# A change to a kernel

A Trainium2 kernel in raw Bass. Each change is traced through the code before it is run; then its result is given, and at the end why.

## The inputs

From the reference program:

~~~python
D_MODEL = 1024
BATCH = 1
SEQ = 256
DEPTH = 2
POOL_WINDOWS = (2, 4, 8, 16)
POOL_GROUP = 128
POOL_WIDTH = POOL_GROUP * len(POOL_WINDOWS)
ATTN_HEADS = 8
HEAD_DIM = 64
ATTN_WIDTH = ATTN_HEADS * HEAD_DIM
MOBA_BLOCK = 256
MOBA_TOPK = 3
Q_CHUNK = 64
RNN_BLOCKS = 10
RNN_BLOCK = 128
RNN_WIDTH = RNN_BLOCKS * RNN_BLOCK
RNN_CONV = 4
RG_C = 8.0
D_FF = 2816
FFN_CONV = 3
EPS = 1e-6
NEG_INF = -1e30
N_EVEN = (DEPTH + 1) // 2
N_ODD = DEPTH // 2
PLE_DIM = 256
Q_BLOCK = 128
MLA_HEADS = 8
MLA_Q_RANK = 256
MLA_KV_RANK = 128
MLA_NOPE = 64
MLA_ROPE = 32
MLA_V = 64
ROPE_THETA = 10000.0
DIFF_HEADS = 4
DIFF_QK = 64
DIFF_V = 128
WIN_HEADS = 8
WIN_KV_HEADS = 2
WIN_GROUP = WIN_HEADS // WIN_KV_HEADS
WIN_HEAD_DIM = 64
WINDOW = 128
N_ALIBI = DIFF_HEADS + WIN_HEADS
N_BRANCH = 3
BRANCH_WIDTH = 512
CONV_WIDTH = 3
IN_COLS = sum(IN_SPLITS)
_drawn_inputs = setup_inputs
def setup_inputs(seed=0):
    out = dict(first_inputs(seed))
    for name, value in second_inputs(seed + 1).items():
        if name != "x":
            out[name + "_2"] = value
    return out
def setup_inputs(seed=0):
    import zlib
    import numpy as np
    out = dict(_drawn_inputs(seed))
    spreads = {}
    factors = {'pa_q_gain': 4.505,
     'pa_k_gain': 4.939,
     'rg_b_a': 8.0,
     'rg_b_x': 8.0,
     'ffn_conv_b': 3.988,
     'g_q_lora_2': 8.0,
     'g_kv_lora_2': 8.0,
     'g_mla_q_2': 8.0,
     'g_mla_k_2': 8.0,
     'g_diff_q_2': 3.311,
     'g_diff_k_2': 3.445,
     'lam_q1_2': 9.197,
     'lam_q2_2': 8.0,
     'lam_k2_2': 5.05,
     'g_diff_out_2': 3.131,
     'g_win_q_2': 8.0,
     'g_win_k_2': 8.0,
     'conv_b_2': 5.702,
     'g_ple_2': 2.692,
     'g_ple_in_2': 7.198}
    for name, (base, spread) in spreads.items():
        noise = np.random.default_rng([zlib.crc32(name.encode()), seed]).standard_normal(out[name].shape)
        drawn = base * np.exp(spread * noise) if base else spread * noise
        out[name] = jnp.asarray(drawn.astype(out[name].dtype))
    for name, factor in factors.items():
        out[name] = (out[name] * factor).astype(out[name].dtype)
    return out
~~~

## The kernel

This version passes the check below. Parts that the changes do not touch are left out, as marked.

~~~python
from contextlib import ExitStack
import concourse.bass as bass
from concourse import mybir
ALU = mybir.AluOpType
ACT = mybir.ActivationFunctionType
AX = mybir.AxisListType
F32 = mybir.dt.float32
F32R = mybir.dt.float32r
I32 = mybir.dt.int32
P = 128
S = 256
D = 1024
DT = D // P
# ... lines 14 to 37 left out
def kind(stage):
    return stage.rstrip("01") if stage != "pa" else "pa"
def unit_bases():
    at, out = 0, {}
# ... lines 42 to 55 left out
    at, out = 0, {}
# ... lines 57 to 60 left out
def build(nc, W, XT, CON, CON0, VEC, PW, RW, PE_T, POSR, POSC, LAM, OUT, stages=STAGES):
# ... lines 62 to 65 left out
    with ExitStack() as ctx:
# ... lines 67 to 70 left out
        bank = [ctx.enter_context(nc.psum_tensor(f"bank{i}", [P, 512], F32)) for i in range(8)]
        raw = sb("raw", [P, NRAW, UW])
        w_hi = sb("w_hi", [P, NW, UW], F32R)
        esink = sb("esink", [P, 8, 2])
        w_lo = sb("w_lo", [P, NW, UW], F32R)
        x = sb("x", [P, DT, S])
        hf = sb("hf", [P, DT, S])
        sq = sb("sq", [P, DT, S])
        crs = sb("crs", [P, 3, S])
# ... lines 80 to 90 left out
        qk = sb("qk", [P, 25, S])
        val = sb("val", [P, 9 * S])
        lg = sb("lg", [P, 2, 512])
        pt = sb("pt", [P, 2, 512])
# ... lines 95 to 99 left out
        sums = sb("sums", [P, 24, 2])
        nsink = small[:, 1:9]
        rec = sb("rec", [P, 4, 2])
        dtmp = crs[:, 0].rearrange("p (a n) -> p a n", a=2)
# ... lines 104 to 107 left out
        hr = (crs[:, 0], crs[:, 1], lg[:, 1, 0:S])
# ... lines 109 to 119 left out
        def c_(name):
            a, w = con_at[name]
            return con[:, a:a + w]
# ... lines 123 to 127 left out
        names = """con_in gain_in vec_in pos_in pa_in pool_in rg_in pe_in out_done
            setup geo_trig geo_ready lam_exp rgc_act rgc_ready
            pick_in spread_in mask_in picked hi_done lo_done w_used
            x_up sq_ready sq_sum st_done rms_done rinv_done hhi_done h_ready scaled
            acc_done br_up mg_up ple_ev h2hi h2_ready
# ... lines 133 to 138 stand in the diff
            emb_ev est_sum est_done erms pehi pe_ready
            first_hi first_lo second_hi second_lo
            act_chain dve_chain pool_chain""".split()
        sems = {n: sem(n) for n in names}
# ... lines 143 to 145 left out
        def plus(c, i, k):
            return c if i is None else i * k + c
# ... lines 148 to 165 left out
        hys = [s for s in used if kind(s) == "hy"]
        atts = [s for s in used if kind(s) in ("pa", "hy")]
        ffs = [s for s in used if kind(s) in ("ffn", "hf")]
        ffs_hf = [s for s in used if kind(s) == "hf"]
        causals = [s for s in used if kind(s) == "ffn"]
        ples = [s for s in used if kind(s) == "ple"]
        def ff_base(s):
            return B[s] + (kind(s) == "hf")
        def stored(n):
            if "pa" in used and B["pa"] <= n < B["pa"] + UNITS["pa"]:
                return first + B["pa"] + PA_ORDER[n - B["pa"]]
            for a in ffs:
                u = n - ff_base(a)
                if kind(a) == "hf" and -1 <= u <= 32:
# ... lines 180 to 184 left out
            if "rg" in used and B["rg"] <= n < B["rg"] + UNITS["rg"]:
                return first + B["rg"] + RG_STORED.index(RG_ORDER[n - B["rg"]])
            for a in hys:
# ... lines 188 to 190 left out
        def scaled_before(s):
            return sum(SCALED[kind(a)] for a in used[:used.index(s)])
# ... lines 193 to 196 left out
        def parts_late(s, step):
            return kind(s) == "hf" or step == FF_STEPS - 1
        LAST = {"pa": [11], "ffn": [32], "rg": [14], "hf": [0, 33], "hy": [26, 28, 30, 34], "ple": [3]}
        gemms = [(s, j) for s in used for j in range(len(LAST[kind(s)]))]
        def ples_of(s):
            return ffs_hf.index(s)
        def acc_ready(eng, s, j, b):
            if b < 3:
                eng.wait_ge(sems["acc_done"], 3 * gemms.index((s, j)) + b + 1)
            else:
                eng.wait_ge(sems["w_used"], B[s] + LAST[kind(s)][j] + 1)
        def acc_free(eng, s, j, b):
            i = gemms.index((s, j))
            if i:
                ps, pj = gemms[i - 1]
                if kind(s) == "hf" and j:
# ... lines 213 to 215 left out
                elif kind(ps) == "hy" and pj < 3:
                    eng.wait_ge(sems["br_up"], 12 * hys.index(ps) + 4 * pj + b + 1)
                elif kind(ps) == "ple":
                    eng.wait_ge(sems["ple_ev"], 4 * ples.index(ps) + b + 1)
                else:
# ... lines 221 to 227 stand in the diff
            return slice(qt * S, (qt + 1) * S)
        def turned(s, qt, kt):
            at = P * (qt + kt) if kind(s) == "pa" else kt * S + qt * P
            return slice(at, at + P)
        def tiles_of(s, qt):
            return range(qt + 1) if kind(s) == "pa" else range(2)
        def total(s, what):
            n = 0
            for a in atts:
                if a == s:
                    break
                n += PLAN[kind(a)][what]
            return n
        def spread_bank(s, k):
# ... lines 242 to 245 left out
            return bank[2 + (total(s, "pairs") + k) % 4]
        def group_turns(s):
            return 4 if kind(s) == "pa" else 10
        def group_of(s, e):
            return bank[e % 4] if e < group_turns(s) else bank[(total(s, "groups") + e) % 2]
        def group_ready(eng, s, e):
# ... lines 252 to 254 left out
            elif e in (7, 8, 10, 11, 12):
                eng.wait_ge(sems["grp_done"], total(s, "parts") + {7: 1, 8: 2, 10: 3, 11: 4, 12: 5}[e])
            else:
                eng.wait_ge(sems["w_used"], ub + {9: 7, 13: 8, 14: 9, 15: 10, 16: 11, 17: 12}.get(e, e - 5) + 1)
        def scale_no(s, e):
            es = [0, 1, 2, 3] if kind(s) == "pa" else [0, 1, 2, 3, 4, 5, 6, 14, 15]
            return scaled_before(s) + es.index(e) + 1 if e in es else None
        def att_maps(s):
            out = []
            if kind(s) == "pa":
                for h in range(8):
                    p = 64 * (h % 2)
                    out.append(dict(q=[(h // 2, p, 64)], k=[(4 + h // 2, p, 64)], dist="causal", slope=2.0 ** -(h + 1),
                                    v=("pa", h), g=h // 4, slot=h % 4, w=64, sink=None, col=h))
                return out
            al = [2.0 ** (-8.0 * (i + 1) / 12) for i in range(12)]
            for h, m in ((0, 0), (1, 0), (0, 1), (1, 1), (2, 0), (3, 0), (2, 1), (3, 1)):
                t, p = 2 * m + h // 2, 64 * (h % 2)
                out.append(dict(q=[(t, p, 64)], k=[(4 + t, p, 64)], dist="plain", slope=al[8 + h],
                                v=("diff", h), g=h, slot=m, w=128, sink=None, col=2 * h + m))
# ... lines 275 to 286 stand in the diff
            o, w = {"pa": ((h // 4) * 512 + kt * 256 + (h % 4) * 64, 64),
                    "diff": ((h // 2) * 512 + kt * 256 + (h % 2) * 128, 128),
                    "mla": (1024 + kt * 512 + h * 64, 64), "win": (2048 + kt * 128 + h * 64, 64)}[which]
            return val[:, o:o + w]
        def ended(s, i):
            ms = att_maps(s)
# ... lines 293 to 299 stand in the diff
            return both[::-1] if kind(s) == "pa" else both
        def use_no(s, what):
            n = total(s, "maps") + total(s, "opairs")
            for i in range(PLAN[kind(s)]["maps"] + 1):
                for u in uses(s, i):
# ... lines 305 to 310 stand in the diff
            return pair(hf, p) if p < 4 else pair(qk, p - 4)
        cq = ot[:].rearrange("p a (b n) -> p (a b) n", b=2)
        block = ctx.enter_context(nc.Block())
        @block.sync
        def _(sp):
# ... lines 316 to 329 left out
            for n in range(NRAW, N_UNITS):
                sp.wait_ge(sems["lo_done"], n - NRAW + 1)
                sp.dma_start(raw[:, n % NRAW], W[stored(n)]).then_inc(raw_in[n % NRAW], 16)
                if n == NRAW:
                    for g in range(4):
                        rows = slice(32 * g, 32 * g + 32)
# ... lines 336 to 340 left out
                elif n == NRAW + 1:
# ... lines 342 to 344 left out
                elif n == NRAW + 2:
                    sp.dma_start(posr, POSR.broadcast_to([P, S])).then_inc(sems["pos_in"], 16)
                    sp.dma_start(posc, POSC).then_inc(sems["pos_in"], 16)
                    sp.dma_start(lamv, LAM.broadcast_to([P, 8 * 64])).then_inc(sems["pos_in"], 16)
# ... lines 349 to 356 left out
        def _(act):
            state = {"split": 2}
            link = Chain(act, "act_chain")
            def split(n0, i=None):
# ... lines 361 to 363 left out
                nc.scalar.activation(w_hi[:, n0 % NW], raw[:, n0 % NRAW], ACT.Copy).then_inc(sems["hi_done"], 1)
# ... lines 365 to 382 left out
            def norm(s, between=None):
# ... lines 384 to 389 left out
                else:
                    nc.scalar.activation(odr[:, 0, 0:1], eps, ACT.Copy)
                    act.wait_ge(first_in, 16)
                    nc.scalar.activation(w_hi[:, 0, 0:UW // 2], raw[:, 0, 0:UW // 2], ACT.Copy).then_inc(sems["first_hi"], 1)
# ... lines 394 to 397 left out
                    nc.scalar.activation(w_hi[:, 0, UW // 2:], raw[:, 0, UW // 2:], ACT.Copy).then_inc(sems["hi_done"], 1)
# ... lines 399 to 401 left out
                    nc.scalar.activation(w_hi[:, 1, 0:UW // 2], raw[:, 1, 0:UW // 2], ACT.Copy).then_inc(sems["second_hi"], 1)
                    act.wait_ge(raw_in[1], 16)
                    nc.scalar.activation(w_hi[:, 1, UW // 2:], raw[:, 1, UW // 2:], ACT.Copy).then_inc(sems["hi_done"], 1)
# ... lines 405 to 417 left out
            def ffn(s):
# ... lines 419 to 421 left out
                T = qk[:, 0:4, :]
# ... lines 423 to 428 left out
                def step(s0, i=None):
# ... lines 430 to 463 left out
                    nc.scalar.activation(pair(y_hi[:, y_slot(s0)], 0), pair(qk, 3), ACT.Copy).then_inc(sems["yhi"], 1)
# ... lines 465 to 490 left out
            def evacuate(s, e, dst, square=None, src=slice(0, 512)):
# ... lines 492 to 501 left out
                if square is not None:
                    last = nc.scalar.activation(square, b[:, src], ACT.Square)
                last.then_inc(sems["in_ev"], 1)
            def token_values(s, e, o, src=0, w=256):
# ... lines 506 to 508 left out
                for kt in range(2):
                    last = nc.scalar.activation(val[:, o + kt * w:o + (kt + 1) * w], b[:, src + kt * w:src + (kt + 1) * w],
                                                ACT.Copy, scale=rinv_t[:, S + kt:S + kt + 1])
                return last
            def set_slot(s, k):
                q = total(s, "pairs") + k
# ... lines 515 to 517 left out
            def set_root(s, j, dim, count):
                act.wait_ge(sems["hst_mm"], total(s, "pairs") + count)
                half = slice((j == 2) * S, (j == 2) * S + S)
                nc.scalar.activation(hr[j], bank[6][:, half], ACT.Sqrt, bias=eps, scale=1.0 / dim)\
                    .then_inc(sems["hroot"], 1)
            def turn(s, u):
                n = use_no(s, u)
                act.wait_ge(sems["pt_done"], n + 1)
                src = bank[6 + n % 2][:]
                if u[0] == "map":
                    w = 3 * P if kind(s) == "pa" else 4 * P
                    nc.scalar.activation(pt[:, u[1] % 2, 0:w], src[:, 0:w], ACT.Copy).then_inc(sems["pt_ev"], 1)
                elif kind(s) == "hy" and u[1] < 2:
                    nc.scalar.activation(ot_tiles(s, u[1]), src, ACT.Copy, scale=v_(f"g_dout{s[-1]}"))\
                        .then_inc(sems["pt_ev"], 1)
                else:
                    nc.scalar.activation(ot_tiles(s, u[1]), src, ACT.Copy).then_inc(sems["pt_ev"], 1)
            def softmax(s, i):
                m, n = att_maps(s)[i], total(s, "maps") + i
                act.wait_ge(sems["lp_done"], n + 1)
                for qt in range(2):
                    p = lg[:, i % 2, q_keys(s, qt)]
                    if m["dist"]:
                        src, sc = p, -1.0
                    else:
                        src, sc = bank[4 + i % 2][:, qt * S:(qt + 1) * S], 1.0
                    if m["sink"] is not None:
                        h = m["sink"]
                        nc.scalar.activation(esink[:, h, qt:qt + 1], v_(f"sink{s[-1]}", h), ACT.Exp,
                                             bias=nm[:, i, qt:qt + 1])
                    last = nc.scalar.activation(p, src, ACT.Exp, bias=nm[:, i, qt:qt + 1], scale=sc,
                                                accum_out=sums[:, m["col"], qt:qt + 1])
# ... lines 550 to 561 stand in the diff
                    if kind(s) == "hy" and i == n - 2:
                        branch_input(s, 0)
                        branch_input(s, 1)
# ... lines 565 to 570 stand in the diff
                                turn(s, u)
                    if i < n and not early and (i or kind(s) == "pa"):
                        softmax(s, i)
                    if kind(s) == "pa" and i == 7:
                        pooled(s, 0)
                    if kind(s) == "hy" and i == 9:
                        act.wait_ge(sems["od_ss"], hys.index(s) + 1)
                        nc.scalar.activation(odr[:], odss[:], ACT.Sqrt, bias=eps, scale=1.0 / 128)\
                            .then_inc(sems["od_root"], 1)
                    if kind(s) == "pa" and i == 5:
                        turn(s, ("pair", 0))
                        act.wait_ge(sems["pt_ev"], use_no(s, ("pair", 0)) + 1)
                        act.wait_ge(sems["w_used"], B[s] + 8)
                        to_h(s, hf, 2)
                    held = (9, n - 1) if kind(s) == "hy" else (5,)
# ... lines 586 to 589 left out
            def to_h(s, src, j):
                nc.scalar.activation(pair(h_hi, j), pair(src, j), ACT.Copy).then_inc(sems["h2hi"], 1)
            def pooled(s, j):
                act.wait_ge(sems["vec_in"], 16)
                act.wait_ge(sems["pm_done"], j + 1)
                for t in range(2):
                    last = nc.scalar.activation(hf[:, 2 * j + t], bank[4 + j][:, t * S:(t + 1) * S], ACT.Copy,
# ... lines 597 to 599 left out
                to_h(s, hf, j)
            def pa(s):
# ... lines 602 to 616 left out
                turn(s, ("pair", 1))
                act.wait_ge(sems["pt_ev"], use_no(s, ("pair", 1)) + 1)
# ... lines 619 to 626 left out
            def rg(s):
# ... lines 628 to 630 left out
                def scaled(u):
                    act.wait_ge(sems["scaled"], c0 + RG_SCALED.index(u) + 1)
# ... lines 633 to 647 left out
                for k in range(RG_STEPS):
                    hb = lambda t, c: rgh[:, 16 * k + 8 * t + c:16 * k + 8 * t + c + 1]
                    col = lambda v, t: v[:, 2 * k + t:2 * k + t + 1]
# ... lines 651 to 686 left out
            def hy(s):
# ... lines 688 to 693 left out
                for e in (2, 3, 4, 5):
                    after(ub + e)
                    if e == 3:
                        act.wait_ge(sems["cst_done"], 2 * L + 2)
                        for j, (dim, w) in enumerate(((256, 0), (128, 1))):
                            nc.scalar.activation(crs[:, j], bank[6][:, j * S:(j + 1) * S], ACT.Sqrt, bias=eps,
# ... lines 700 to 702 left out
                nc.scalar.activation(y_hi[:, 0].rearrange("p a n -> p (a n)"), ot[:, 0], ACT.Copy)
                nc.scalar.activation(y_hi[:, 1, 0], ot[:, 1, 0:S], ACT.Copy).then_inc(sems["chi"], 1)
# ... lines 705 to 725 left out
                b = bank[(total(s, "groups") + 15) % 2]
                nc.scalar.activation(qk[:, 12], b[:, 0:S], ACT.Copy)
# ... lines 728 to 733 left out
                after(ub + 12)
                attention(s, {2 * j + 1: ub + 13 + j for j in range(12)})
                act.dma_start(val[:, 0:512], PE_T[int(c)]).then_inc(sems["pe_in"], 16)
                act.wait_ge(sems["in_ev"], total(s, "groups") + 30)
                for b in range(3):
                    g = wide[:, 8 * b:8 * b + 8].rearrange("p a n -> p (a n)")
                    nc.scalar.activation(g, g, ACT.Sigmoid).then_inc(sems["sig_done"], 1)
# ... lines 741 to 747 stand in the diff
                for j in range(4):
                    act.wait_ge(sems["mg_up"], 4 * L + j + 1)
                    to_h(s, sq, j)
                after(ub + 30)
                act.wait_ge(sems["pe_in"], 16 * (L + 1))
                nc.scalar.activation(y_hi[:, 1].rearrange("p a n -> p (a n)"), val[:, 0:512], ACT.Copy).then_inc(sems["pehi"], 1)
                for n in range(31, 34):
                    after(ub + n)
            def ple(s):
                L, ub = ples.index(s), B[s]
                norm(s)
                after(ub + 1)
                i = used.index(s) + 1
                for b in range(4):
                    act.wait_ge(sems["scaled"], scaled_before(s) + b + 1)
                    nc.scalar.activation(pair(wide, 8 + b), bank[b][:], ACT.Sigmoid).then_inc(sems["ple_ev"], 1)
                    if i < len(used):
                        if b == 1:
                            after(ub + 2)
                        elif b == 2:
# ... lines 768 to 770 left out
            def hf_(s):
                L = ples_of(s)
                def embedding():
                    for b in range(4):
                        acc_ready(act, s, 0, b)
                        for t in range(2):
                            nc.scalar.activation(wide[:, 2 * b + t], bank[b][:, t * S:(t + 1) * S], ACT.Copy,
# ... lines 778 to 781 left out
                nc.scalar.activation(crs[:, 1], bank[3][:, 0:S], ACT.Sqrt, bias=eps, scale=1.0 / D).then_inc(sems["erms"], 1)
                ffn(s)
            act.wait_ge(sems["setup"], 1)
            for s in used:
# ... lines 786 to 791 left out
                else:
                    {"pa": pa, "rg": rg, "hy": hy, "hf": hf_, "ple": ple}[k](s)
        @block.vector
        def _(dve):
# ... lines 796 to 821 left out
            def norm(s, between=None):
# ... lines 823 to 844 left out
                V.tensor_tensor(sq[:, 0], sq[:, 0], sq[:, 1], ALU.add).then_inc(sems["sq_sum"], 1)
# ... lines 846 to 851 left out
                V.reciprocal(rinv_t[:, 0:w], rinv_t[:, 0:w]).then_inc(sems["rinv_done"], 1)
# ... lines 853 to 860 left out
            def evacuate(s, e, dst):
                group_ready(dve, s, e)
                z = group_of(s, e)[:].rearrange("p (a n) -> p a n", a=2)
                V.tensor_tensor(dst, z, rinv.unsqueeze(1).broadcast_to([P, 2, S]), ALU.mult).then_inc(sems["in_ev"], 1)
# ... lines 865 to 870 left out
            def update(s, j):
                for b in range(4):
                    acc_ready(dve, s, j, b)
                    V.tensor_tensor(pair(x, b), pair(x, b), bank[b][:], ALU.add).then_inc(sems["x_up"], 1)
                    onward(s, b)
            def embedding(s):
# ... lines 877 to 880 left out
                V.tensor_tensor(wide[:, 8], wide[:, 8], wide[:, 9], ALU.add).then_inc(sems["est_sum"], 1)
            def ffn(s):
# ... lines 883 to 885 left out
                T = qk[:, 0:4, :]
# ... lines 887 to 968 left out
            def geometry(part):
                A, K = geo[:, 2], geo[:, 3]
                if part == 0:
# ... lines 972 to 981 left out
                    V.tensor_reduce(lamt[:, 0:4], lamp, AX.X, ALU.add).then_inc(sems["lam_exp"], 1)
# ... lines 983 to 990 left out
                else:
                    V.tensor_tensor(c_("win_mask"), c_("win_mask"), pair(geo, 0), ALU.add)
            def cosines():
                dve.wait_ge(sems["geo_trig"], 2)
                link(V.tensor_tensor(half_sin, half_sin, half_sin, ALU.mult))
                V.tensor_scalar(geo[:, 2], half_sin, -2.0, 1.0, ALU.mult, ALU.add).then_inc(sems["geo_ready"], 1)
                dve.wait_ge(sems["geo_ready"], 1)
                dve.wait_ge(sems["lam_exp"], 2)
                for a in range(2):
                    link(V.tensor_tensor(lamt[:, 8 + a:9 + a], lamt[:, 4 + 2 * a:5 + 2 * a], lamt[:, 5 + 2 * a:6 + 2 * a],
                                         ALU.subtract))
                    link(V.tensor_scalar(lamt[:, 8 + a:9 + a], lamt[:, 8 + a:9 + a], LAM0[a], None, ALU.add))
            def set_scale(s, j):
                dve.wait_ge(sems["hroot"], total(s, "sets") + j + 1)
                V.reciprocal(hr[j], hr[j]).then_inc(sems["hr_ready"], 1)
            def head_norm(s, k, tiles, gains):
                q = total(s, "pairs") + k
# ... lines 1008 to 1012 left out
            def logits(s, i):
                m, n = att_maps(s)[i], total(s, "maps") + i
                dve.wait_ge(sems["s_done"], n + 1)
                src = bank[4 + i % 2]
                if m["dist"]:
                    if i >= 2:
                        dve.wait_ge(sems["pt_done"], use_no(s, ("map", i - 2)) + 1)
                    w = 3 * P if m["dist"] == "causal" else 4 * P
                    d = {"causal": pa_con[:, 0:w], "win": c_("win_mask"),
# ... lines 1022 to 1024 left out
                    if m["dist"] == "causal":
                        for qt in range(2):
                            red = V.tensor_reduce(nm[:, i, qt:qt + 1], lg[:, i % 2, q_keys(s, qt)], AX.X, ALU.min)
                    else:
                        red = V.tensor_reduce(nm[:, i], lg[:, i % 2].rearrange("p (a n) -> p a n", a=2), AX.X, ALU.min)
                    if m["sink"] is not None:
                        link(red)
                        red = V.tensor_scalar(nm[:, i], nm[:, i], nsink[:, m["sink"]:m["sink"] + 1], None, ALU.min)
                else:
                    red = V.tensor_reduce(nm[:, i], src[:].rearrange("p (a n) -> p a n", a=2), AX.X, ALU.max, negate=True)
                red.then_inc(sems["lp_done"], 1)
            def outputs(s, g):
                K, ms = kind(s), att_maps(s)
# ... lines 1038 to 1053 stand in the diff
                        last = V.tensor_tensor(dst[:, q], src[:, q], rec[:, 0:4, q].unsqueeze(2).broadcast_to([P, 4, 64]),
                                               ALU.mult)
                    last.then_inc(sems["o_ev"], 1)
                    return
                h, L = g, hys.index(s)
                link(V.tensor_scalar(rec[:, 1], rec[:, 1], lamt[:, 8 + int(s[-1]):9 + int(s[-1])], None, ALU.mult))
                for q in range(2):
                    last = V.tensor_scalar(dtmp[:, q], O[:, q * S + 128:q * S + 256], rec[:, 1, q:q + 1], None, ALU.mult)
                link(last)
                od = ot[:, h // 2].rearrange("p (q h d) -> p q h d", q=2, h=2)[:, :, h % 2]
                for q in range(2):
                    last = V.scalar_tensor_tensor(out=od[:, q], in0=O[:, q * S:q * S + 128], scalar=rec[:, 0, q:q + 1],
                                                  in1=dtmp[:, q], op0=ALU.mult, op1=ALU.subtract)
                last.then_inc(sems["od_free"], 1)
                dve.wait_ge(sems["od_free"], 4 * L + h + 1)
                for q in range(2):
                    link(V.tensor_tensor(dtmp[:, q], od[:, q], od[:, q], ALU.mult))
# ... lines 1071 to 1076 stand in the diff
                    .then_inc(sems["h2_ready"], 1)
            def attention(s, fillers):
                n = PLAN[kind(s)]["maps"]
                logits(s, 0)
                logits(s, 1)
                if kind(s) == "hy":
# ... lines 1083 to 1088 left out
                    pg = lambda t: v_("pa_gain", t)
                    head_norm(s, 2, (2, 3), (pg(2), pg(3)))
                    head_norm(s, 3, (6, 7), (pg(6), pg(7)))
                    after(B[s] + 4)
# ... lines 1093 to 1098 stand in the diff
                        evacuate(s, *fillers[i][1:])
                    if kind(s) == "pa" and i == 5:
                        low_heads(s, 0, 2)
                    if i + 2 < n:
                        logits(s, i + 2)
                    if kind(s) == "hy" and i == 11:
                        L = hys.index(s)
                        dve.wait_ge(sems["od_root"], L + 1)
                        link(V.reciprocal(odr[:], odr[:]))
                        link(V.tensor_scalar(odr[:], odr[:], 1.0 - LAM0[int(s[-1])], None, ALU.mult))
                        for p in range(2):
                            for q in range(2):
                                o = ot[:, p].rearrange("p (q h d) -> p q h d", q=2, h=2)[:, q]
                                last = V.tensor_tensor(o, o, odr[:, 2 * p:2 * p + 2, q].unsqueeze(2)
                                                       .broadcast_to([P, 2, 128]), ALU.mult)
# ... lines 1114 to 1124 stand in the diff
                for e in range(2):
                    scale_group(s, e)
                    after(ub + e)
                dve.wait_ge(sems["vec_in"], 16)
# ... lines 1129 to 1149 left out
            def rg_constants():
                dve.wait_ge(sems["rgc_act"], 2)
                e, ln, u, msk, t = rgt[:, 1], rgt[:, 2], rgt[:, 3], rgt[:, 4], rgt[:, 5]
                link(V.tensor_scalar(u, e, 1.0, -1.0, ALU.add, ALU.add))
                link(V.tensor_scalar(msk, u, 0.0, None, ALU.is_equal))
                link(V.tensor_tensor(u, u, msk, ALU.add))
                link(V.tensor_tensor(ln, ln, msk, ALU.add))
                link(V.reciprocal(u, u))
# ... lines 1158 to 1160 left out
                link(V.tensor_tensor(t, t, ln, ALU.add))
# ... lines 1162 to 1164 left out
            def rg(s):
                norm(s)
                at = lambda u: B[s] + RG_ORDER.index(u)
                def gate(k):
                    dve.wait_ge(sems["w_used"], at(f"g{k}") + 1)
                    g = qk[:, 2:4] if k % 2 == 0 else qk[:, 22:24]
                    V.tensor_tensor(g, bank[4][:].rearrange("p (a n) -> p a n", a=2),
                                    rinv.unsqueeze(1).broadcast_to([P, 2, S]), ALU.mult).then_inc(sems["scaled"], 1)
# ... lines 1173 to 1186 left out
                def gates(k):
# ... lines 1188 to 1194 left out
                    V.scalar_tensor_tensor(out=pair(qk, 6), in0=pair(qk, 6), scalar=1.0, in1=pair(qk, 4),
                                           op0=ALU.add, op1=ALU.mult).then_inc(sems["rm"], 1)
# ... lines 1197 to 1260 left out
            def low_merged(s, j):
                dve.wait_ge(sems["h2hi"], 4 * atts.index(s) + j + 1)
                V.tensor_tensor(pair(h_lo, j), pair(sq, j), pair(h_hi, j).bitcast(F32), ALU.subtract)\
                    .then_inc(sems["h2_ready"], 1)
            def hy(s):
# ... lines 1266 to 1294 left out
                rotate(crs[:, 2:3], 1, bank[7], 2 * L).then_inc(sems["kro_done"], 1)
# ... lines 1296 to 1307 left out
                dve.wait_ge(sems["bc_done"], total(s, "pairs") + 10)
# ... lines 1309 to 1341 left out
            def ple(s):
# ... lines 1343 to 1346 left out
                for b in range(4):
# ... lines 1348 to 1355 left out
                    V.tensor_tensor(pair(x, b), pair(x, b), pair(wide, 8 + b), ALU.add).then_inc(sems["x_up"], 1)
# ... lines 1357 to 1367 left out
        def _(pool):
# ... lines 1369 to 1386 left out
            def pooling(s):
                pool.wait_ge(sems["pa_in"], 32)
                for half in range(2):
                    pool.wait_ge(sems["in_ev"], total(s, "groups") + 6 + half)
# ... lines 1391 to 1434 left out
        def _(pe):
            T = nc.tensor
# ... lines 1437 to 1530 left out
            def ffn(s):
                f, ub, causal = ffs.index(s), ff_base(s), kind(s) == "ffn"
                def step(s0, i=None):
# ... lines 1534 to 1537 left out
                    if s0:
                        unit(a, i)
                        if s0 >= 2:
                            if causal:
                                pe.wait_ge(sems["cvu"], plus(FF_STEPS * causals.index(s) + s0 - 1, i, 2))
# ... lines 1543 to 1578 left out
            def embedding_sum(s):
                pe.wait_ge(sems["est_sum"], ples_of(s) + 1)
                T.matmul(bank[3][:, 0:S], ones, wide[:, 8], start=True, stop=True).then_inc(sems["est_done"], 1)
# ... lines 1582 to 1598 left out
            def set_stat(s, half, k, pairs, group, before=None):
                if group is not None:
                    pe.wait_ge(sems["in_ev"], total(s, "groups") + group + 1)
# ... lines 1602 to 1609 left out
                m.then_inc(sems["hst_mm"], len(pairs))
# ... lines 1611 to 1615 left out
            def broadcast(s, j, k, pairs):
                q = total(s, "pairs") + k
                pe.wait_ge(sems["hr_ready"], total(s, "sets") + j + 1)
                if kind(s) == "hy" and k >= 10:
                    pe.wait_ge(sems["qk_done"], q)
                    pe.wait_ge(sems["rope_done"], hys.index(s) + 1)
                elif q + len(pairs) > 4:
                    pe.wait_ge(sems["qk_done"], q + len(pairs) - 4)
# ... lines 1624 to 1633 left out
            def broadcast_ropes(s, j, k, half):
                q = total(s, "pairs") + k
                pe.wait_ge(sems["hr_ready"], total(s, "sets") + j + 1)
# ... lines 1637 to 1642 left out
            def scores(s, i):
                ms = att_maps(s)
                for j in (i - 2, i - 1):
                    if j >= 0:
                        pe.wait_ge(sems["lp_done" if ms[j]["dist"] else "exp_done"], total(s, "maps") + j + 1)
                if kind(s) == "pa" and i == 4:
                    pe.wait_ge(sems["qk_done"], total(s, "pairs") + 4)
                n = len(ms[i]["q"])
                for qt in range(2):
                    for a in range(n):
                        for m, b in ((ms[i], bank[4]), (ms[i + 1], bank[5])):
                            (tq, p, w), (tk, _, _) = m["q"][a], m["k"][a]
                            keys = q_keys(s, qt)
                            last = T.matmul(b[:, keys], qk[p:p + w, tq, qt * P:(qt + 1) * P],
                                            qk[p:p + w, tk, 0:keys.stop - keys.start], start=a == 0, stop=a == n - 1)
                            if qt and a == n - 1:
                                last.then_inc(sems["s_done"], 1)
            def transposed(s, u):
                n = use_no(s, u)
                if n >= 2:
                    pe.wait_ge(sems["pt_ev"], n - 1)
                b = bank[6 + n % 2]
                if u[0] == "map":
                    pe.wait_ge(sems["exp_done"], total(s, "maps") + u[1] + 1)
                    src = lg[:, u[1] % 2]
                else:
                    pe.wait_ge(sems["o_ev"], total(s, "opairs") + u[1] + 1)
                    src = ot[:, u[1] % 2]
                for qt in range(2):
                    for kt in range(2):
                        if u[0] == "map":
                            if kt not in tiles_of(s, qt):
                                continue
                            to, at = turned(s, qt, kt), q_keys(s, qt).start + kt * P
                        else:
                            to, at = slice(kt * S + qt * P, kt * S + qt * P + P), qt * S + kt * P
                        m = T.transpose(b[:, to], src[:, at:at + P], c_("ident"))
                m.then_inc(sems["pt_done"], 1)
            def outputs(s, i):
                m = att_maps(s)[i]
                g = total(s, "ogroups") + m["g"]
                if kind(s) == "pa" and i == 0:
                    pe.wait_ge(sems["qk_done"], total(s, "pairs") + 4)
                if kind(s) == "pa" and i == 4:
                    pe.wait_ge(sems["in_ev"], total(s, "groups") + 8)
# ... lines 1688 to 1697 stand in the diff
                    o = b[:, qt * S + m["slot"] * m["w"]:qt * S + (m["slot"] + 1) * m["w"]]
                    for kt in tiles_of(s, qt):
                        last = T.matmul(o, pt[:, i % 2, turned(s, qt, kt)], value(m["v"], kt),
# ... lines 1701 to 1714 stand in the diff
                        transposed(s, u)
            def half_units(s, n0, e0, count):
                def fill(i):
                    if i >= 2 * count:
# ... lines 1719 to 1727 left out
            def pa(s):
                ub = B[s]
                p0, g0 = total(s, "pairs"), total(s, "groups")
# ... lines 1731 to 1742 left out
                set_stat(s, 0, 2, [two(2), two(6)], 3, ("hroot", total(s, "sets") + 1))
# ... lines 1744 to 1754 left out
                a = atts.index(s)
# ... lines 1756 to 1758 left out
                transposed(s, ("map", 0))
# ... lines 1760 to 1771 left out
                def pooled(j):
                    pe.wait_ge(sems["lp_done"], total(s, "maps") + 7 + j)
# ... lines 1774 to 1787 left out
                pe.wait_ge(sems["o_ev"], total(s, "opairs") + 1)
# ... lines 1789 to 1793 left out
                def pair_one():
                    pe.wait_ge(sems["o_ev"], total(s, "opairs") + 2)
# ... lines 1796 to 1803 left out
            def rg(s):
# ... lines 1805 to 1811 left out
                def gate(k):
# ... lines 1813 to 1815 left out
                    pe.wait_ge(sems["scaled"], c0 + RG_SCALED.index(f"g{k - 1}") + 1)
# ... lines 1817 to 1860 left out
            def hy(s):
# ... lines 1862 to 1869 left out
                def latent_sums():
# ... lines 1871 to 1874 left out
                    T.matmul(bank[6][:, S:2 * S], ones, sq[:, 6], start=True, stop=True).then_inc(sems["cst_done"], 1)
# ... lines 1876 to 1879 left out
                T.matmul(bank[7][:, 0:S], c_("perm"), crs[:, 2], start=True, stop=True).then_inc(sems["rope_mm"], 1)
# ... lines 1881 to 1891 left out
                def latent_values(kt):
# ... lines 1893 to 1895 left out
                    m.then_inc(sems["grp_done" if kt == 0 else "w_used"], 1)
# ... lines 1897 to 1907 left out
                set_stat(s, 0, 7, [[((c_("rope"), t, False), t) for t in range(2)]], 9)
# ... lines 1909 to 1911 left out
                set_stat(s, 0, 10, [[((c_("krope"), g, False), 0) for g in (2, 3)]], None, ("krsq", L + 1))
# ... lines 1913 to 1923 left out
                for t in range(2):
                    m = T.matmul(bank[7][:, t * S:(t + 1) * S], c_("perm"), qk[:, 17 + t], start=True, stop=True)
# ... lines 1926 to 1938 left out
                for b in range(3):
                    for j in range(2):
                        p = 2 * b + j
                        pe.wait_ge(sems["b_ready"], 6 * L + p + 1)
# ... lines 1943 to 1952 stand in the diff
                    pe.wait_ge(sems["h2_ready"], 4 * atts.index(s) + j + 1)
                    onto(s, 3, ub + 31 + j, h_parts(j), j == 0, j == 3)
            def ple(s):
# ... lines 1956 to 1960 left out
                onto_last_two(s, 0, ub + 2, [h_parts(2), h_parts(3)], used.index(s) + 1 < len(used))
            for s in used:
                k = kind(s)
                if k in ("ffn", "hf"):
                    ffn(s)
                else:
                    {"pa": pa, "rg": rg, "hy": hy, "ple": ple}[k](s)
def const_table():
    import numpy as np
    at, width = columns(CONSTS)
# ... lines 1971 to 1976 left out
    put("ident", np.eye(P))
# ... lines 1978 to 2133 left out
~~~

## The check

Each version is built for the chip and then run in the instruction-level simulator with its race detector on. The run must end, and the outputs must be finite and agree with the reference within bounds. A version can fail by a data race, a semaphore race, a deadlock, NaN or inf, wrong values, a read of memory that it has not written, or a refusal by the build. The simulator fills memory that was never written with NaN and refuses most reads of bytes that still belong to an earlier tile.

## Change 1, to the kernel above

~~~diff
--- before.py
+++ after.py
@@ -133,6 +133,7 @@
             grp_done in_ev hst_mm krsq hroot hr_ready bc_done qk_done
             cst_done crms cf_done chi c_ready rope_mm rope_done kro_done
             s_done lp_done exp_done pt_done pt_ev pv_done o_ev od_free od_ss od_root
+            row_rec row_mm row_ev row_out
             pool_p pm_done psc sig_done bhi b_ready
             tu tg cvu cvg gelu ymul yhi ffy
             rgelu rexp rgin rtx xcv rmm rsig rth rm rsb rgy ryhi ry_ready
@@ -221,7 +222,7 @@
                     eng.wait_ge(sems["x_up"], 4 * NORM[ps] + b + 1)
         PLAN = {
             "pa": dict(groups=8, parts=0, pairs=4, sets=2, maps=8, ogroups=2, opairs=2),
-            "hy": dict(groups=30, parts=5, pairs=13, sets=3, maps=24, ogroups=8, opairs=6)}
+            "hy": dict(groups=30, parts=5, pairs=13, sets=3, maps=24, ogroups=12, opairs=2)}
         def q_keys(s, qt):
             if kind(s) == "pa":
                 return slice(qt * P, qt * P + (qt + 1) * P)
@@ -275,12 +276,12 @@
             for h in (0, 4, 1, 5, 2, 6, 3, 7):
                 p = 64 * (h // 4)
                 out.append(dict(q=[(8 + h % 4, p, 64)], k=[(12, p, 64)], dist="win", slope=al[h],
-                                v=("win", h // 4), g=4 + h // 4, slot=h % 4, w=64, sink=h, col=8 + h))
+                                v=("win", h // 4), g=4 + h % 4, slot=h // 4, w=64, sink=h, col=8 + h))
             for h in range(8):
                 p, r = 64 * (h % 2), 32 * (h % 4)
                 out.append(dict(q=[(13 + h // 2, p, 64), (17 + h // 4, r, 32)],
                                 k=[(19 + h // 2, p, 64), (23 + h // 4, r, 32)], dist=None, slope=None,
-                                v=("mla", h), g=6 + h // 4, slot=h % 4, w=64, sink=None, col=16 + h))
+                                v=("mla", h), g=8 + h // 2, slot=h % 2, w=64, sink=None, col=16 + h))
             return out
         def value(v, kt):
             which, h = v
@@ -293,7 +294,7 @@
             if i < 0 or i >= len(ms):
                 return None
             return ms[i]["g"] if all(m["g"] != ms[i]["g"] for m in ms[i + 1:]) else None
-        TURNS = {"pa": {5: [0], 8: [1]}, "hy": {12: [0], 13: [1], 16: [2], 17: [3], 21: [4], 24: [5]}}
+        TURNS = {"pa": {5: [0], 8: [1]}, "hy": {12: [0], 13: [1]}}
         def uses(s, i):
             n = PLAN[kind(s)]["maps"]
             both = ([("map", i)] if i < n else []) + [("pair", p) for p in TURNS[kind(s)].get(i, [])]
@@ -305,6 +306,16 @@
                     if u == what:
                         return n
                     n += 1
+        def row_no(s, k):
+            return 8 * hys.index(s) + k + 1
+        def row_bank(s, k):
+            return bank[2 + (total(s, "ogroups") + 4 + k) % 2]
+        def row_cols(k):
+            a = (8 + k) if k < 4 else (16 + 2 * (k - 4))
+            return slice(a, a + 5, 4) if k < 4 else slice(a, a + 2)
+        row_inv = (crs[:, 1], crs[:, 2])
+        row_pair = lambda k: rec[:, 2 * (k % 2):2 * (k % 2) + 2]
+        rows_of = {2: 4, 3: 4, 4: 6, 5: 8}
         def ot_tiles(s, p):
             if kind(s) == "pa":
                 return pair(hf, 2 + p)
@@ -550,12 +561,19 @@
                 last.then_inc(sems["exp_done"], 1)
             def branch_input(s, p):
                 ub = B[s]
-                act.wait_ge(sems["pt_ev"], use_no(s, ("pair", p)) + 1)
-                if p >= 2:
+                if p < 2:
+                    act.wait_ge(sems["pt_ev"], use_no(s, ("pair", p)) + 1)
+                else:
+                    act.wait_ge(sems["row_out"], 8 * hys.index(s) + rows_of[p])
                     act.wait_ge(sems["w_used"], ub + 25 + p - 1)
                     after(ub + 25 + p - 2)
                 nc.scalar.activation(y_hi[:, p % 2].rearrange("p a n -> p (a n)"), ot_tiles(s, p), ACT.Copy)\
                     .then_inc(sems["bhi"], 1)
+            def row_copy(s, k):
+                act.wait_ge(sems["row_mm"], row_no(s, k))
+                if k >= 2:
+                    act.wait_ge(sems["row_out"], row_no(s, k - 2))
+                nc.scalar.activation(row_inv[k % 2], row_bank(s, k)[:, S:2 * S], ACT.Copy).then_inc(sems["row_ev"], 1)
             def attention(s, fillers):
                 n = PLAN[kind(s)]["maps"]
                 for i in range(n + 1):
@@ -565,6 +583,8 @@
                     early = i % 2 == 1 and i < n and not att_maps(s)[i]["dist"] or kind(s) == "pa" and i == 7
                     if early:
                         softmax(s, i)
+                    if kind(s) == "hy" and i % 2 and i >= 11:
+                        row_copy(s, (i - 11) // 2)
                     if i:
                         for u in uses(s, i - 1):
                             if kind(s) == "hy" or u[0] == "map":
@@ -741,7 +761,7 @@
                     if b < 2:
                         branch_input(s, b + 2)
                     if b == 0:
-                        turn(s, ("pair", 5))
+                        row_copy(s, 7)
                 branch_input(s, 4)
                 branch_input(s, 5)
                 after(ub + 29)
@@ -1038,16 +1058,11 @@
                 mine = sorted((m for m in ms if m["g"] == g), key=lambda m: m["col"])
                 a, n, gg = mine[0]["col"], len(mine), total(s, "ogroups") + g
                 dve.wait_ge(sems["pv_done"], gg + 1)
-                if mine[0]["sink"] is not None:
-                    h = mine[0]["sink"]
-                    link(V.tensor_tensor(sums[:, a:a + n], sums[:, a:a + n], esink[:, h:h + n], ALU.add))
                 link(V.reciprocal(rec[:, 0:n], sums[:, a:a + n]))
                 O = bank[2 + gg % 2]
                 pairs = total(s, "opairs")
-                if K == "pa" or g >= 4:
-                    p = g if K == "pa" else g - 2
-                    if p >= 2:
-                        dve.wait_ge(sems["pt_done"], use_no(s, ("pair", p - 2)) + 1)
+                if K == "pa":
+                    p = g
                     src = O[:].rearrange("p (q h d) -> p q h d", q=2, h=4)
                     dst = ot[:, p % 2].rearrange("p (q h d) -> p q h d", q=2, h=4)
                     for q in range(2):
@@ -1071,6 +1086,24 @@
                 last = V.tensor_reduce(odss[:, h], dtmp, AX.X, ALU.add)
                 if h == 3:
                     last.then_inc(sems["od_ss"], 1)
+            def row_recs(s, k):
+                a, r = row_cols(k), row_pair(k)
+                dve.wait_ge(sems["exp_done"], total(s, "maps") + 8 + 2 * k + 2)
+                if k < 4:
+                    link(V.tensor_tensor(sums[:, a], sums[:, a], esink[:, k:k + 5:4], ALU.add))
+                V.reciprocal(r, sums[:, a]).then_inc(sems["row_rec"], 1)
+            def row_outputs(s, k):
+                b, z = row_bank(s, k), row_inv[k % 2]
+                dve.wait_ge(sems["row_ev"], row_no(s, k))
+                dve.wait_ge(sems["pv_done"], total(s, "ogroups") + 4 + k + 1)
+                if k >= 4:
+                    V.tensor_tensor(qk[:, k - 4], b[:, 0:S], z, ALU.mult).then_inc(sems["row_out"], 1)
+                    return
+                to = slice(64 * (k % 2), 64 * (k % 2) + 64)
+                for c in range(2):
+                    at = slice(64 * c, 64 * c + 64)
+                    last = V.tensor_tensor(hf[to, 4 + 2 * c + k // 2], b[at, 0:S], z[at], ALU.mult)
+                last.then_inc(sems["row_out"], 1)
             def low_heads(s, n, j):
                 dve.wait_ge(sems["h2hi"], 4 * atts.index(s) + n + 1)
                 V.tensor_tensor(pair(h_lo, j), pair(hf, j), pair(h_hi, j).bitcast(F32), ALU.subtract)\
@@ -1093,6 +1126,8 @@
                 for i in range(1, n, 2):
                     if i + 1 < n:
                         logits(s, i + 1)
+                    if kind(s) == "hy" and i >= 11:
+                        row_outputs(s, (i - 11) // 2)
                     if i in fillers and fillers[i][2] is None:
                         values(s, fillers[i][1], 512)
                     elif i in fillers:
@@ -1114,11 +1149,16 @@
                             last.then_inc(sems["o_ev"], 1)
                     if kind(s) == "pa" and i == 7:
                         low_heads(s, 1, 0)
-                    for e in (i - 1, i):
-                        if ended(s, e) is not None:
-                            outputs(s, ended(s, e))
+                    if kind(s) == "hy" and i >= 9:
+                        row_recs(s, (i - 9) // 2)
+                    else:
+                        for e in (i - 1, i):
+                            if ended(s, e) is not None:
+                                outputs(s, ended(s, e))
                     if i in fillers:
                         after(fillers[i][0])
+                if kind(s) == "hy":
+                    row_outputs(s, 7)
             def pa(s):
                 ub = B[s]
                 norm(s)
@@ -1688,10 +1728,7 @@
                 if kind(s) == "hy" and i == 0:
                     pe.wait_ge(sems["in_ev"], total(s, "groups") + 18)
                 if m["slot"] == 0 and m["g"] >= 2:
-                    if kind(s) == "hy" and m["g"] - 2 < 4:
-                        pe.wait_ge(sems["od_free"], 4 * hys.index(s) + m["g"] - 1)
-                    else:
-                        pe.wait_ge(sems["o_ev"], total(s, "opairs") + m["g"] - 2 - 2 + 1)
+                    pe.wait_ge(sems["od_free"], 4 * hys.index(s) + m["g"] - 1)
                 pe.wait_ge(sems["pt_ev"], use_no(s, ("map", i)) + 1)
                 b = bank[2 + g % 2]
                 for qt in range(2):
@@ -1701,14 +1738,36 @@
                                         start=kt == 0, stop=kt == tiles_of(s, qt)[-1])
                 if ended(s, i) is not None:
                     last.then_inc(sems["pv_done"], 1)
+            def row_weights(s, k):
+                if k < 2:
+                    pe.wait_ge(sems["od_free"], 4 * hys.index(s) + 3 + k)
+                else:
+                    pe.wait_ge(sems["row_out"], row_no(s, k - 2))
+                pe.wait_ge(sems["row_rec"], row_no(s, k))
+                b = row_bank(s, k)
+                for qt in range(2):
+                    m = T.transpose(b[:, S + qt * P:S + (qt + 1) * P],
+                                    row_pair(k)[:, :, qt].unsqueeze(2).broadcast_to([P, 2, 64]), c_("ident"))
+                m.then_inc(sems["row_mm"], 1)
+            def row_pairs(s, k):
+                ms, i, b = att_maps(s), 8 + 2 * k, row_bank(s, k)
+                row_weights(s, k)
+                pe.wait_ge(sems["pt_ev"], use_no(s, ("map", i + 1)) + 1)
+                for kt in range(2):
+                    for c in range(2):
+                        last = T.matmul(b[64 * c:64 * c + 64, 0:S], value(ms[i + c]["v"], kt), pt[:, c, kt * S:(kt + 1) * S],
+                                        start=kt == 0, stop=kt == 1, skip_group_check=True)
+                last.then_inc(sems["pv_done"], 1)
             def attention(s, fill):
                 n = PLAN[kind(s)]["maps"]
                 for i in range(n):
                     if i % 2 and i + 1 < n:
                         scores(s, i + 1)
                     fill(i)
-                    if i:
+                    if 1 <= i <= 8:
                         outputs(s, i - 1)
+                    elif i >= 10 and i % 2 == 0:
+                        row_pairs(s, (i - 10) // 2)
                     if i == 0:
                         pe.wait_ge(sems["qk_done"], total(s, "pairs") + 13)
                     for u in uses(s, i):
@@ -1943,10 +2002,9 @@
                         if p == 0:
                             pe.wait_ge(sems["in_ev"], g0 + 30)
                             onto(s, b, ub + 25, y_parts(0), True, False, between={
-                                2: lambda: outputs(s, 23),
-                                4: lambda: pe.wait_ge(sems["o_ev"], total(s, "opairs") + 5),
-                                6: lambda: pe.wait_ge(sems["o_ev"], total(s, "opairs") + 6)})
-                            transposed(s, ("pair", 5))
+                                2: lambda: row_pairs(s, 7),
+                                4: lambda: pe.wait_ge(sems["row_out"], row_no(s, 6)),
+                                6: lambda: pe.wait_ge(sems["row_out"], row_no(s, 7))})
                         else:
                             onto(s, b, ub + 25 + p, y_parts(p % 2), j == 0, j == 1)
                 for j in range(4):
~~~

### Trace

1. The hunks, in order.
 - Semaphores `row_rec row_mm row_ev row_out` are added.
 - PLAN for hy: `ogroups` 8→12, `opairs` 6→2.
 - `att_maps`: win maps get g=4+h%4, slot h//4; mla maps get g=8+h//2, slot h%2.
 - TURNS for hy keeps pairs 0 and 1.
 - Helpers: `row_no`, `row_bank` (banks 2/3), `row_cols`, `row_inv` (crs 1 and 2), `row_pair` (rec halves), `rows_of`.
 - ACT: `branch_input` for p>=2 waits `row_out`; `row_copy` is new, called in the loop for odd i>=11.
 - ACT tail: `turn(pair 5)` becomes `row_copy(s, 7)`.
 - DVE: the sink add and the g>=4 path leave `outputs`; `row_recs` and `row_outputs` are new.
 - DVE loop: `row_outputs` for i>=11, `row_recs` for i>=9, and `row_outputs(s, 7)` at the end.
 - PE: `row_weights` and `row_pairs` are new; the loop calls them for even i>=10, and `row_pairs(7)` runs in the branch unit's `between`.

2. Indices. For k=0, `row_cols` is slice(8,13,4), columns 8 and 12, which are heads 0 and 4. Maps 8 and 9 are heads 0 and 4. For k=3 it gives 11 and 15, and esink 3:8:4 gives 3 and 7. For k=4 it gives 16 and 17, mla heads 0 and 1, maps 16 and 17. k=7 gives 22 and 23. Every column agrees with its `col`.

3. Does each result land in the branch tile? Win head h=4c+k belongs at hf tile 4+h//2, partitions 64*(h%2). The code writes tile 4+2c+k//2, partitions 64*(k%2), the same place. Mla pair k writes all 128 partitions of qk tile k-4, heads 2(k-4) and 2(k-4)+1. `rows_of` 4, 4, 6, 8 covers the last writers of pairs 2 to 5. Closed.

4. Orientation. `pt` for hy is at kt*S+qt*P with keys on partitions, so `pt[:, c, kt*S:(kt+1)*S]` is keys × 256 queries. With `value` as stationary the output is 64 × 256, placed at partitions 64c. The weights transpose has free pattern (2,64) with a repeated value, so row 64c+d holds rec[q,c]. This matches the multiplication. Both DVE inputs start at 64c, and only one is in PSUM.

5. Accumulation bits. Transposes write columns S:2S, then the kt=0 matmuls clear bits on quadrants 0,1 and 2,3 separately. The Trainium skill's PSUM page says that only bits, not data, are cleared in the bank × written quadrants, so kt=1 adds correctly and the transposed row survives.

6. Bank reuse. ogroups before hy0 is 2 if pa is used, so k=0 takes bank 2, k=1 bank 3. Waits are od_free 4L+3 (group 2) and 4L+4 (group 3), then row_out of k-2. The reciprocals of pair k rewrite a rec half only after `row_outputs(k-1)`; in particular `row_recs(2)` at i=13 follows earlier `row_ev` waits that imply the k=0 transpose is complete. Closed.

7. Does ACT's copy share a bank with PE writes? PE at i=10 issues the transposes, increments `row_mm`, waits only `pt_ev` of map 9, then writes columns 0:S. ACT issues the turn of map 9 at i=10 and `row_copy(0)` at i=11. `pt_ev` is therefore already available before the copy, and no wait on `row_ev` exists on PE. The bytes are disjoint (S:2S against 0:S), but bank and quadrants are equal. The PSUM page says such a pair collides if simultaneous, even at disjoint columns. This is an unordered bank sharing, a collision where the timing overlaps.

8. Loop progress for k=0: `row_recs(0)` at DVE i=9 waits exp_done of map 9; PE transposes at i=10; ACT copies at i=11; DVE `row_outputs(0)` at i=11 waits row_ev 1 and pv_done. PE's `scores(12)` at i=11 needs logits of maps 10 and 11, done at DVE i=9. No cycle. A middle trip, k=3: row_recs at i=15 needs exp_done of map 15, PE transposes at i=16, copy and output at i=17. The last in-loop copy is i=23, k=6. It waits row_mm of k=6, which PE gives at i=22, and row_out of k=4, which DVE gives at i=19. No cycle.

9. The tail, k=7. PE calls `row_pairs(s, 7)` at `between` key 2 of unit ub+25. That unit then waits at key 4 for row_out of k=6 and at key 6 for `row_out >= row_no(s, 7)` = 8L+8. DVE produces that increment in `row_outputs(s, 7)`, after `dve.wait_ge(sems["row_ev"], row_no(s, k))` = 8L+8. The eighth `row_ev` comes only from ACT's `row_copy(s, 7)`, since the loop supplied k=0..6.

10. Can ACT reach that copy? In the tail at b=0 ACT runs `branch_input(s, b + 2)` first, then `row_copy(s, 7)`. With p=2 the first call waits row_out 8L+4, met in the loop, and then `w_used >= ub + 25 + p - 1` = ub+26. The convention `B[s] + LAST + 1` makes ub+26 the completion of unit ub+25, and the wait protects y_hi slot 0, which that unit reads.

11. Could unit ub+25 report w_used before key 6? `onto` is left out. Its keys 2, 4 and 6 match eight output tiles over four banks, and the key 6 wait guards bank 3, where k=7 lies (2+4+7=13, odd). `acc_ready` takes w_used as the sign for b=3, so the unit's increment stands at its bank 3 work, after key 6. The old code held no cycle: key 6 then waited `o_ev` from DVE, and `transposed(pair 5)` followed the unit, so ACT's turn could follow `branch_input(2)`. The new copy inherited that place while the unit now depends on it.

12. The cycle is ACT on w_used ub+26, PE on row_out 8L+8, DVE on row_ev 8L+8, and ACT's own later `row_copy(7)`. No other engine increments these counts, so timing cannot break it. It is met at the first hy stage.

13. Weighing: the stop in steps 9 to 12 holds on every schedule. The bank sharing of step 7 comes earlier in time; it is ranked second here. The forecast is a deadlock at the end of the first hy attention.

Verdict before the run: it deadlocks (chance of passing: 4 in 100).

### Result

The version was refused by the build.

~~~text
AssertionError: matmul: the stationary operand (lhsT) lowers to [[8, 128], [2, 2], [0, 64]], which must be a [K, M] pattern with exactly one free dimension (got 3 dims including the partition dim); slice or rearrange lhsT so its free dims merge (the compiler back end: "RHS AP can only have one free dimension")
  line 1997, in hy: attention(s, half_units(s, ub + 13, 18, 12))
  line 1770, in attention: row_pairs(s, (i - 10) // 2)
  line 1754, in row_pairs: row_weights(s, k)
  line 1749, in row_weights: m = T.transpose(b[:, S + qt * P:S + (qt + 1) * P],
~~~

## Trying a fix

The message refuses the stationary operand of `T.transpose` in `row_weights`. `row_pair(k)[:, :, qt].unsqueeze(2).broadcast_to([P, 2, 64])` lowers to 128 partitions at step 8, two heads at step 2 and 64 repeats at step 0. The steps 2 and 0 cannot merge, so two free dims remain. Step 4 checked only the values. The change's new line needs one head per instruction: a `[P, 64]` operand against `ident`, output at partitions `64 * c`; no copy of `rec` is needed. Two faults behind the refusal are mended too. Steps 9 to 12: `row_copy(s, 7)` must precede `branch_input(s, 2)`. Step 7: `row_pairs` must await `row_ev` before writing the bank and quadrants that ACT reads. No other printed stationary operand has two free dims.

~~~diff
--- before.py
+++ after.py
@@ -759,8 +759,8 @@
                     g = wide[:, 8 * b:8 * b + 8].rearrange("p a n -> p (a n)")
                     nc.scalar.activation(g, g, ACT.Sigmoid).then_inc(sems["sig_done"], 1)
+                    if b == 0:
+                        row_copy(s, 7)
                     if b < 2:
                         branch_input(s, b + 2)
-                    if b == 0:
-                        row_copy(s, 7)
                 branch_input(s, 4)
                 branch_input(s, 5)
@@ -1747,10 +1747,13 @@
                 b = row_bank(s, k)
                 for qt in range(2):
-                    m = T.transpose(b[:, S + qt * P:S + (qt + 1) * P],
-                                    row_pair(k)[:, :, qt].unsqueeze(2).broadcast_to([P, 2, 64]), c_("ident"))
+                    for c in range(2):
+                        m = T.matmul(b[64 * c:64 * c + 64, S + qt * P:S + (qt + 1) * P],
+                                     row_pair(k)[:, c, qt:qt + 1].broadcast_to([P, 64]), c_("ident"),
+                                     start=True, stop=True)
                 m.then_inc(sems["row_mm"], 1)
             def row_pairs(s, k):
                 ms, i, b = att_maps(s), 8 + 2 * k, row_bank(s, k)
                 row_weights(s, k)
+                pe.wait_ge(sems["row_ev"], row_no(s, k))
                 pe.wait_ge(sems["pt_ev"], use_no(s, ("map", i + 1)) + 1)
                 for kt in range(2):
~~~

Each stationary operand now has one free dim of step 0, and its product with `ident` gives the same rows. The last of four matmuls still posts `row_mm`. The new wait closes no cycle: ACT copies pair k at its turn 11+2k, needing nothing later than the row matmuls, and the tail copy now precedes the wait on unit ub+25. Left-out lines, a zero-step operand refused by a later check, and left-out readers of `crs` or `hf` remain the risks. Chance of passing: 70 in 100.

The patched version passed the check.

The run confirms that one-free-dim operands build and that the patched version finishes correctly; it was not run on a chip. This cures the refusal. "needs one head per instruction" is too strong: a stored 128-column row would also do. The `row_ev` wait and the moved `row_copy(s, 7)` were not tested alone, and the move rests on the left-out `onto`. PE gives up overlapping its value products with ACT's copy.

## Why change 1 failed

The rule comes from the message: without DoubleRow, the stationary operand of a matmul or transpose must lower to exactly one free dimension, so its free dims must merge. No single step describes 64 repeats of one element followed by 64 of another. Before the change, the transposes in `transposed` read `src[:, at:at + P]`, one contiguous run of 128, so the rule was met. The call is first reached at `row_pairs(s, 0)`, at i=10.

The trace in hindsight. Step 4 went wrong. It wrote that the weights transpose "has free pattern (2,64) with a repeated value" and checked only which values come out. Whether a matmul-type instruction may take that pattern as its stationary operand was not asked. Step 13 therefore forecast the wrong outcome: the build refused the version before any schedule could run.

The deadlock of steps 9 to 12 was not run, since no program was built from the failing version. Its ACT order is printed, but step 11 inferred from `acc_ready` when the unit signals `w_used`, which is likely rather than shown. The patched version does not have that cycle: `row_copy(s, 7)` now stands before `branch_input(s, b + 2)`.

The bank sharing of step 7 was not run either. There `row_copy` waited on `row_mm` and, from k=2, on `row_out` of k-2, while PE could go on to columns 0:S. In the patched version PE waits on `row_ev` of the same pair before it writes those columns.

To carry over. When a change feeds a strided and broadcast view to a PE transpose or matmul, write out its step and count pairs and check that the free dimensions of the stationary operand merge into one before following the schedule.
